# A change to a kernel

A Trainium2 kernel in Tile. Each change is traced through the code before it is run; then its result is given, and at the end why.

## The inputs

From the reference program:

~~~python
D_MODEL = 1024
BATCH = 1
SEQ = 256
DEPTH = 2
D_MIX = D_MODEL
D_CONV = D_MIX // 4
D_POOL = D_MIX // 4
D_ATTN = D_MIX // 2
N_HEADS = 4
HEAD_DIM = D_ATTN // (2 * N_HEADS)
V_DIM = 2 * HEAD_DIM
CONV_WIDTH = 31
POOL_WINDOWS = (2, 4, 8, 16)
N_POOL_GROUPS = len(POOL_WINDOWS)
POOL_GROUP_DIM = D_POOL // N_POOL_GROUPS
D_FF = 256 * ((8 * D_MODEL // 3 + 255) // 256)
D_IN = 2 * D_CONV + D_POOL + 3 * D_ATTN
Q_BLOCK = 128
NORM_EPS = 1e-6
kernel_name = "hybrid_conv_pool_diffattn_encoder"
_drawn_inputs = setup_inputs
def setup_inputs(seed: int = 0) -> dict:
    key = jax.random.key(seed)
    ks = iter(jax.random.split(key, 32))
    def nrm(shape, scale):
        return jax.random.normal(next(ks), shape, jnp.float32) * scale
    def gain(shape):
        return 1.0 + 0.02 * jax.random.normal(next(ks), shape, jnp.float32)
    L = DEPTH
    return {
        "x": nrm((BATCH, SEQ, D_MODEL), 1.0),
        "ffn1_norm": gain((L, D_MODEL)),
        "ffn1_w_gate": nrm((L, D_MODEL, D_FF), D_MODEL ** -0.5),
        "ffn1_w_up": nrm((L, D_MODEL, D_FF), D_MODEL ** -0.5),
        "ffn1_w_down": nrm((L, D_FF, D_MODEL), D_FF ** -0.5),
        "mix_norm": gain((L, D_MODEL)),
        "w_in": nrm((L, D_MODEL, D_IN), D_MODEL ** -0.5),
        "conv_dw": nrm((L, CONV_WIDTH, D_CONV), CONV_WIDTH ** -0.5),
        "conv_dw_bias": nrm((L, D_CONV), 0.02),
        "conv_ln_gain": gain((L, D_CONV)),
        "conv_ln_bias": nrm((L, D_CONV), 0.02),
        "pool_w": nrm((L, N_POOL_GROUPS, POOL_GROUP_DIM, POOL_GROUP_DIM), POOL_GROUP_DIM ** -0.5),
        "pool_scale": 1.0 + 0.1 * jax.random.normal(next(ks), (L, D_POOL), jnp.float32),
        "q_norm": gain((L, HEAD_DIM)),
        "k_norm": gain((L, HEAD_DIM)),
        "lambda_q1": nrm((L, HEAD_DIM), 0.1),
        "lambda_k1": nrm((L, HEAD_DIM), 0.1),
        "lambda_q2": nrm((L, HEAD_DIM), 0.1),
        "lambda_k2": nrm((L, HEAD_DIM), 0.1),
        "attn_subln": gain((L, V_DIM)),
        "w_out": nrm((L, D_MIX, D_MODEL), D_MIX ** -0.5),
        "ffn2_norm": gain((L, D_MODEL)),
        "ffn2_w_gate": nrm((L, D_MODEL, D_FF), D_MODEL ** -0.5),
        "ffn2_w_up": nrm((L, D_MODEL, D_FF), D_MODEL ** -0.5),
        "ffn2_w_down": nrm((L, D_FF, D_MODEL), D_FF ** -0.5),
        "post_norm": gain((L, D_MODEL)),
    }
def setup_inputs(seed=0):
    import zlib
    import numpy as np
    out = dict(_drawn_inputs(seed))
    spreads = {}
    factors = {'ffn1_norm': 3.661,
     'conv_dw_bias': 3.641,
     'conv_ln_gain': 6.276,
     'conv_ln_bias': 6.417,
     'q_norm': 4.612,
     'k_norm': 4.516,
     'attn_subln': 4.428,
     'ffn2_norm': 5.508}
    for name, (base, spread) in spreads.items():
        noise = np.random.default_rng([zlib.crc32(name.encode()), seed]).standard_normal(out[name].shape)
        drawn = base * np.exp(spread * noise) if base else spread * noise
        out[name] = __import__('jax').numpy.asarray(drawn.astype(out[name].dtype))
    for name, factor in factors.items():
        out[name] = (out[name] * factor).astype(out[name].dtype)
    return out
~~~

## The kernel

This version passes the check below. Lines that stand in the diff are not repeated here, as marked.

~~~python
# ... lines 1 to 5 stand in the diff
from concourse._compat import with_exitstack
F32 = mybir.dt.float32
F32R = mybir.dt.float32r
AF = mybir.ActivationFunctionType
ALU = mybir.AluOpType
AX = mybir.AxisListType
P = 128
SEQ = 256
D = 1024
FF = 2816
NFB = FF // P
DEPTH = 2
NH = 4
EPS = 1e-6
CW = 31
PADC = CW // 2
WINDOWS = (2, 4, 8, 16)
PPAD = 8
C_FFN1, C_MIX, C_FFN2, C_POST = 0, 8, 16, 24
C_DW = 32
C_DWB = C_DW + 2 * CW
C_LNG = C_DWB + 2
C_LNB = C_LNG + 2
C_PSC = C_LNB + 2
C_QG = C_PSC + 2
C_KG = C_QG + 1
C_SUB = C_KG + 1
NPAR = C_SUB + 1
PIECES_PER_LAYER = 2 * (NFB + NFB // 2) + 9 + 4
class WeightStream:
    LOOK = 5
    def __init__(self, nc, src, raw_pool, hi_pool, lo_pool):
        self.nc, self.src = nc, src
        self.raw_pool, self.hi_pool, self.lo_pool = raw_pool, hi_pool, lo_pool
        self.n = src.shape[0]
        self.ready = []
    def _issue(self):
        nc, i = self.nc, len(self.ready)
        raw = self.raw_pool.tile([P, 2048], F32, tag="raw", name=f"raw{i}")
        nc.sync.dma_start(raw, self.src[i])
        hi = self.hi_pool.tile([P, 2048], F32R, tag="hi", name=f"whi{i}")
        lo = self.lo_pool.tile([P, 2048], F32R, tag="lo", name=f"wlo{i}")
        for h in range(2):
            s = slice(h * 1024, h * 1024 + 1024)
            nc.scalar.copy(hi[:, s], raw[:, s])
            nc.vector.tensor_sub(lo[:, s], raw[:, s], hi[:, s].bitcast(F32))
        self.ready.append((hi, lo))
    def get(self, i):
        while len(self.ready) < min(self.n, i + self.LOOK):
            self._issue()
        return self.ready[i]
@with_exitstack
def trunk_kernel(
    ctx: ExitStack,
    tc: tile.TileContext,
    x_in: bass.AP,
    weights: bass.AP,
    params: bass.AP,
    pool_w: bass.AP,
    lambdas: bass.AP,
    post_rows: bass.AP,
    consts: bass.AP,
    out: bass.AP,
):
    nc = tc.nc
    cpool = ctx.enter_context(tc.tile_pool(name="cpool", bufs=1))
    rawp = ctx.enter_context(tc.tile_pool(name="rawp", bufs=2))
    hip = ctx.enter_context(tc.tile_pool(name="hip", bufs=5))
    lop = ctx.enter_context(tc.tile_pool(name="lop", bufs=5))
    slab = ctx.enter_context(tc.tile_pool(name="slab", bufs=31))
# ... lines 76 to 87 stand in the diff
        if scale is None:
            nc.scalar.copy(dst_hi, src)
            nc.vector.tensor_sub(dst_lo, src, dst_hi.bitcast(F32))
        else:
            nc.scalar.activation(dst_hi, src, AF.Copy, scale=scale)
            nc.vector.scalar_tensor_tensor(
                out=dst_lo, in0=src, scalar=scale, in1=dst_hi.bitcast(F32),
                op0=ALU.mult, op1=ALU.subtract,
            )
    def mm3(acc, a, b, first, last):
        nc.tensor.matmul(acc, lhsT=a[0], rhs=b[0], start=first, stop=False)
        nc.tensor.matmul(acc, lhsT=a[0], rhs=b[1], start=False, stop=False)
        nc.tensor.matmul(acc, lhsT=a[1], rhs=b[0], start=False, stop=last)
    x = [[cpool.tile([P, 512], F32, tag=f"x{t}{c}", name=f"x{t}{c}") for c in range(2)] for t in range(2)]
    for c in range(2):
        for t in range(2):
            nc.sync.dma_start(x[t][c], x_in[t * P:(t + 1) * P, c * 512:(c + 1) * 512])
    cst = cpool.tile([P, P + NH * 384 + 512], F32, tag="cst", name="cst")
    nc.scalar.dma_start(cst[:, :P], consts[:, :P])
    par = cpool.tile([P, DEPTH * NPAR], F32, tag="par", name="par")
    nc.scalar.dma_start(par, params)
    ident = cst[:, :P]
    def slope_dist(h, t):
        o = P + h * 384 + (1 - t) * P
        return cst[:, o:o + 256]
# ... lines 113 to 120 stand in the diff
    nc.gpsimd.memset(mhalf, -0.5)
    stream = WeightStream(nc, weights, rawp, hip, lop)
    stream.get(0)
    nc.gpsimd.dma_start(cst[:, P:], consts[:, P:])
    lam_in = slab_tile("lam_in", F32)
# ... lines 126 to 149 stand in the diff
            self.xT = [None] * 8
            self.ss = small.tile([P, 2, 2], F32, tag="ss", name=f"{name}_ss")
            if post is not None:
                self.ssg = small.tile([P, 2, 2], F32, tag="ssg", name=f"{name}_ssg")
# ... lines 154 to 160 stand in the diff
                        nc.tensor.transpose(
                            tr[:, j * 256 + t * P:j * 256 + (t + 1) * P], x[t][c][:, k * P:(k + 1) * P], ident)
                for j in range(2):
                    k = c * 4 + kp * 2 + j
                    s = slab_tile(f"{name}_xT{k}")
                    split(s[:, :256], s[:, 256:], tr[:, j * 256:(j + 1) * 256], self.gains[:, k:k + 1])
# ... lines 167 to 196 stand in the diff
                for c in range(2):
                    for t in range(2):
                        nc.vector.tensor_scalar(x[t][c], x[t][c], rp[:, t:t + 1], None, op0=ALU.mult)
    pos = [0]
    def next_piece():
        pos[0] += 1
        return stream.get(pos[0] - 1)
    def ffn(norm, name, on_chunk):
        hT = []
# ... lines 206 to 212 stand in the diff
            for half, ks in order:
                acc = (pg, pu)[half]
                for k in ks:
                    o = half * 1024 + k * P
                    mm3(acc[:, :SEQ], (wh[:, o:o + P], wl[:, o:o + P]), xT[k], k == 0, k == 7)
            if j == 0:
                norm.factor()
                rh = small.tile([P, 2], F32, tag="rh", name=f"{name}_rh")
                nc.vector.tensor_scalar(rh, norm.r, 0.5, None, op0=ALU.mult)
            t = tmp.tile([P, 2, SEQ], F32, tag="gu", name=f"{name}_t{j}", bufs=3)
            nc.vector.tensor_mul(t[:, 0], pg[:, :SEQ], norm.r_bc)
            nc.scalar.activation(t[:, 1], t[:, 0], AF.Silu)
            nc.vector.tensor_mul(t[:, 0], t[:, 1], pu[:, :SEQ])
            s = slab_tile(f"{name}_hT{j}")
            split(s[:, :256], s[:, 256:], t[:, 0])
            hT.append((s[:, :256], s[:, 256:]))
        acc = None
        for i in range(NFB // 2):
            wh, wl = next_piece()
            for half in range(2):
# ... lines 233 to 239 stand in the diff
                        o = (s % 4) * 512
                        h = tuple(v[:, t * P:(t + 1) * P] for v in hT[k])
                        mm3(acc[t], h, (wh[:, o:o + 512], wl[:, o:o + 512]), k == 0, k == NFB - 1)
                if s0 % NFB == NFB - 2:
                    for t in range(2):
                        nc.vector.scalar_tensor_tensor(
                            out=x[t][c], in0=acc[t], scalar=rh[:, t:t + 1], in1=x[t][c],
                            op0=ALU.mult, op1=ALU.add)
                    on_chunk(c)
    def mixer(l, norm, neg_lam, q_gain, sub_gain, on_chunk):
        name = f"mx{l}"
        xT = norm.xT
        yT = [None] * 8
        pw_raw = slab_tile(f"{name}_pwr", F32)[:, :256]
        nc.gpsimd.dma_start(pw_raw, pool_w[:, l * 256:(l + 1) * 256])
        pw = slab_tile(f"{name}_pw")
        split(pw[:, :256], pw[:, 256:], pw_raw)
        def gemm_T(acc, piece, half):
# ... lines 258 to 351 stand in the diff
            if g == 0:
                res = s2
                nc.gpsimd.tensor_tensor(
                    s4[64:, lo_c:hi_c], s2[64:, lo_c - 1:hi_c - 1], s2[64:, lo_c + 1:hi_c + 1], op=ALU.add)
                nc.gpsimd.tensor_copy(s2[64:, lo_c:hi_c], s4[64:, lo_c:hi_c])
            else:
                s8 = slab_tile(f"{name}_s8{g}", F32)[:, :W]
                s16 = slab_tile(f"{name}_s16{g}", F32)[:, :W]
                res = s8
                nc.gpsimd.tensor_tensor(s4[:, 2:W - 1], s2[:, 1:W - 2], s2[:, 3:W], op=ALU.add)
                nc.gpsimd.tensor_tensor(s8[:, 4:W - 3], s4[:, 2:W - 5], s4[:, 6:W - 1], op=ALU.add)
                nc.gpsimd.tensor_tensor(
                    s16[64:, lo_c:hi_c], s8[64:, lo_c - 4:hi_c - 4], s8[64:, lo_c + 4:hi_c + 4], op=ALU.add)
                nc.gpsimd.tensor_copy(s8[64:, lo_c:hi_c], s16[64:, lo_c:hi_c])
# ... lines 366 to 432 stand in the diff
        for g in range(2):
            nc.vector.tensor_sub(cv[g], cv[g], pm[:, :SEQ])
# ... lines 435 to 457 stand in the diff
            for c in range(2):
                for t in range(2):
                    for j in range(2):
                        ki = i * 2 + j
                        o = (j * 2 + c) * 512
                        h = tuple(a[:, t * P:(t + 1) * P] for a in yT[korder[ki]])
                        mm3(acc[t][c], h, (wh[:, o:o + 512], wl[:, o:o + 512]), ki == 0, ki == 7)
        for c in range(2):
            for t in range(2):
                nc.vector.tensor_add(x[t][c], x[t][c], acc[t][c])
            on_chunk(c)
    norm = Norm(pcol(0, C_FFN1, 8), "n0a")
    for c in range(2):
        norm.chunk(c)
    lam_p = slab_tile("lam_p", F32)[:, :256].rearrange("p (a b c) -> p a b c", a=DEPTH, b=2)
    lam_s = cpool.tile([P, DEPTH, 2], F32, tag="lam_s", name="lam_s")
    neg_lam = cpool.tile([P, DEPTH], F32, tag="neg_lam", name="neg_lam")
    derived = cpool.tile([P, DEPTH, 2], F32, tag="derived", name="derived")
    for l in range(DEPTH):
        linit = 0.8 - 0.6 * math.exp(-0.3 * l)
        nc.gpsimd.tensor_tensor(lam_p[:, l], lam_in[:, l, 0:4:2], lam_in[:, l, 1:4:2], op=ALU.mult)
        nc.vector.tensor_reduce(lam_s[:, l], lam_p[:, l], axis=AX.X, op=ALU.add)
        nc.scalar.activation(lam_s[:, l], lam_s[:, l], AF.Exp)
        nc.gpsimd.tensor_tensor(neg_lam[:, l:l + 1], lam_s[:, l, 1:2], lam_s[:, l, 0:1], op=ALU.subtract)
        nc.gpsimd.tensor_scalar(neg_lam[:, l:l + 1], neg_lam[:, l:l + 1], 1.0, -linit, op0=ALU.mult, op1=ALU.add)
        nc.gpsimd.tensor_scalar(derived[:, l, 0:1], pcol(l, C_QG), -0.125, 0.0, op0=ALU.mult, op1=ALU.add)
        nc.gpsimd.tensor_scalar(derived[:, l, 1:2], pcol(l, C_SUB), 1.0 - linit, 0.0, op0=ALU.mult, op1=ALU.add)
    gcomb = cpool.tile([P, 8], F32, tag="gcomb", name="gcomb")
    nc.gpsimd.tensor_tensor(gcomb, pcol(0, C_POST, 8), pcol(1, C_FFN1, 8), op=ALU.mult)
    for l in range(DEPTH):
        nxt = Norm(pcol(l, C_MIX, 8), f"n{l}m")
        ffn(norm, f"f{l}a", nxt.chunk)
        norm, nxt = nxt, Norm(pcol(l, C_FFN2, 8), f"n{l}b")
        post = load_post(l)
        mixer(l, norm, neg_lam[:, l:l + 1], derived[:, l, 0:1], derived[:, l, 1:2], nxt.chunk)
        norm = nxt
        if l + 1 < DEPTH:
            nxt = Norm(gcomb, f"n{l + 1}a", post=post)
            ffn(norm, f"f{l}b", nxt.chunk)
            norm = nxt
            continue
        ss = small.tile([P, 2, 2], F32, tag="ss", name="fin_ss")
# ... lines 500 to 511 stand in the diff
                nc.vector.scalar_tensor_tensor(
                    out=x[t][c], in0=x[t][c], scalar=r[:, t:t + 1], in1=post[:, c * 512:(c + 1) * 512],
# ... lines 514 to 520 stand in the diff
        u = wu.reshape(8, P, NFB, P).transpose(2, 1, 0, 3)
        gu = np.stack([g, u], axis=2).reshape(NFB, P, 2048)
        d = wd.reshape(NFB, P, 2, 512).transpose(2, 0, 1, 3).reshape(NFB // 2, 4, P, 512)
        return [gu, d.transpose(0, 2, 1, 3).reshape(NFB // 2, P, 2048)]
    def blocks(w, cols):
        b = [w[:, c:c + P].reshape(8, P, P).transpose(1, 0, 2).reshape(P, 1024) for c in cols]
        return np.concatenate(b, axis=1)[None]
    def nat(w):
        return w.reshape(2, 4, P, 512).transpose(0, 2, 1, 3).reshape(2, P, 2048)
    parts = []
    for l in range(DEPTH):
# ... lines 532 to 540 stand in the diff
    return np.concatenate(parts, axis=0)
def _pack_params(np, a):
    cols = []
    for l in range(DEPTH):
        for n in ("ffn1_norm", "mix_norm", "ffn2_norm", "post_norm"):
            cols.append(a[n][l].reshape(8, P).T)
        cols.append(a["conv_dw"][l].reshape(CW, 2, P).transpose(2, 1, 0).reshape(P, 2 * CW))
        for n in ("conv_dw_bias", "conv_ln_gain", "conv_ln_bias", "pool_scale"):
            cols.append(a[n][l].reshape(2, P).T)
        for n in ("q_norm", "k_norm"):
            cols.append(np.concatenate([a[n][l], a[n][l]])[:, None])
        cols.append(a["attn_subln"][l][:, None])
    return np.ascontiguousarray(np.concatenate(cols, axis=1))
def _pack_pool(np, a):
    w = np.zeros((P, DEPTH, 2, P), np.float32)
    for l in range(DEPTH):
        for g in range(4):
            o = (g % 2) * 64
            w[o:o + 64, l, g // 2, o:o + 64] = a["pool_w"][l, g]
    return w.reshape(P, DEPTH * 2 * P)
def _consts(np):
    ident = np.eye(P, dtype=np.float32)
    p = np.arange(P)[:, None]
    dist = np.abs(p - np.arange(384)[None, :] + P).astype(np.float32)
    sd = [dist * np.float32(2.0 ** (-8.0 * (h + 1) / NH)) for h in range(NH)]
    t = np.arange(SEQ)
    inv = []
    for g in range(2):
        m = np.zeros((P, SEQ), np.float32)
        for j in range(2):
            w = WINDOWS[g * 2 + j]
            cnt = np.clip(t + w // 2, 0, SEQ) - np.clip(t - w // 2, 0, SEQ)
            m[j * 64:(j + 1) * 64] = (1.0 / cnt).astype(np.float32)
        inv.append(m)
    return np.ascontiguousarray(np.concatenate([ident] + sd + inv, axis=1))
def kernel(**inputs):
    import numpy as np
    import concourse.bacc as bacc
    from concourse.bass_utils import run_bass_kernel_spmd
    a = {k: np.asarray(v) for k, v in inputs.items()}
    arrays = {
        "x": np.ascontiguousarray(a["x"].reshape(SEQ, D)),
        "weights": _pack_weights(np, a),
        "params": _pack_params(np, a),
        "pool_w": _pack_pool(np, a),
        "lambdas": np.ascontiguousarray(
            np.stack([a["lambda_q1"], a["lambda_k1"], a["lambda_q2"], a["lambda_k2"]], axis=1).reshape(-1)),
        "post_rows": np.ascontiguousarray(a["post_norm"]),
        "consts": _consts(np),
    }
    nc = bacc.Bacc("TRN2", target_bir_lowering=False, num_devices=1)
    args = []
    for name, v in arrays.items():
        args.append(nc.dram_tensor(f"in_{name}", v.shape, mybir.dt.from_np(v.dtype), kind="ExternalInput").ap())
    args.append(nc.dram_tensor("out_y", (SEQ, D), F32, kind="ExternalOutput").ap())
    with tile.TileContext(nc) as tc:
        trunk_kernel(tc, *args)
    r = run_bass_kernel_spmd(nc, [{f"in_{k}": v for k, v in arrays.items()}], core_ids=[0])
    return r.results[0]["out_y"].reshape(1, SEQ, D)
~~~

## The check

Each version is built for the chip and then run in the instruction-level simulator with its race detector on. The run must end, and the outputs must be finite and agree with the reference within bounds. A version can fail by a data race, a semaphore race, a deadlock, NaN or inf, wrong values, a read of memory that it has not written, or a refusal by the build. The simulator fills memory that was never written with NaN and refuses most reads of bytes that still belong to an earlier tile. Tile gives a tile its slot at its first write; tiles of one tag take their slots in the order in which the code first writes them, while other ready work may be reordered; a deadlock over slots is found when the kernel is built.

## Change 1, to the kernel above

~~~diff
--- before.py
+++ after.py
@@ -1,5 +1,5 @@
 import math
-from contextlib import ExitStack
+from contextlib import ExitStack, contextmanager
 import concourse.bass as bass
 import concourse.tile as tile
 from concourse import mybir
@@ -76,12 +76,8 @@
     tmp = ctx.enter_context(tc.tile_pool(name="tmp", bufs=2))
     small = ctx.enter_context(tc.tile_pool(name="small", bufs=4))
     ps = ctx.enter_context(tc.tile_pool(name="ps", bufs=2, space=bass.MemoryType.PSUM))
-    def mm_tile(name):
-        return ps.tile([P, 512], F32, tag="mm", bufs=4, name=name)
-    def tr_tile(name):
-        return ps.tile([P, 512], F32, tag="tr", bufs=2, name=name)
-    def mi_tile(name):
-        return ps.tile([P, 512], F32, tag="mi", bufs=2, name=name)
+    def bank(name):
+        return ps.tile([P, 512], F32, tag="bank", bufs=8, name=name)
     def slab_tile(name, dt=F32R):
         return slab.tile([P, 512], dt, tag="s", name=name)
     def split(dst_hi, dst_lo, src, scale=None):
@@ -113,8 +109,12 @@
     inv_cnt = [cst[:, P + NH * 384 + g * 256:P + NH * 384 + (g + 1) * 256] for g in range(2)]
     def pcol(l, c, n=1):
         return par[:, l * NPAR + c:l * NPAR + c + n]
-    ones = cpool.tile([P, P], F32, tag="ones", name="ones")
-    nc.gpsimd.memset(ones, 1.0)
+    mean_v = cpool.tile([P, 2], F32, tag="mean_v", name="mean_v")
+    nc.gpsimd.memset(mean_v, 1.0 / P)
+    half_mean = cpool.tile([P, 2], F32, tag="half_mean", name="half_mean")
+    nc.gpsimd.memset(half_mean, 0.0)
+    for c in range(2):
+        nc.gpsimd.memset(half_mean[c * 64:(c + 1) * 64, c:c + 1], 1.0 / 64.0)
     ones_ln = cpool.tile([P, P], F32, tag="ones_ln", name="ones_ln")
     nc.gpsimd.memset(ones_ln, 1.0 / 256.0)
     mhalf = cpool.tile([P, 32], F32, tag="mhalf", name="mhalf")
@@ -126,24 +126,26 @@
     nc.gpsimd.dma_start(lam_in, lambdas.partition_broadcast(P))
     lam_in = lam_in.rearrange("p (a b c) -> p a b c", a=DEPTH, b=4)
     zpad = [cpool.tile([P, SEQ + 2 * PADC], F32, tag=f"zpad{g}", name=f"zpad{g}") for g in range(2)]
-    upad = [cpool.tile([P, SEQ + 2 * PPAD], F32, tag=f"upad{g}", name=f"upad{g}") for g in range(2)]
+    upad = cpool.tile([P, 2, SEQ + 2 * PPAD], F32, tag="upad", name="upad")
     for z in zpad:
         nc.gpsimd.memset(z, 0.0)
-    for u in upad:
-        nc.gpsimd.memset(u, 0.0)
+    nc.gpsimd.memset(upad, 0.0)
     def load_post(l):
         t = cpool.tile([P, D], F32, tag="post", name=f"post{l}")
         nc.gpsimd.dma_start(t, post_rows[l].partition_broadcast(P))
         return t
     def rsqrt_small(dst, src, n):
         nc.gpsimd.tensor_tensor(dst, src, mhalf[:, :n], op=ALU.pow)
-    def bcast_rows(cols, name):
-        dg = tmp.tile([P, SEQ], F32, tag="diag", name=f"{name}_diag")
-        bc = mi_tile(f"{name}_bc")
+    def bcast_rows(dst, cols):
         for t in range(2):
-            nc.gpsimd.tensor_scalar(dg[:, t * P:(t + 1) * P], ident, cols[t], 0.0, op0=ALU.mult, op1=ALU.add)
-            nc.tensor.matmul(bc[:, t * P:(t + 1) * P], lhsT=ones, rhs=dg[:, t * P:(t + 1) * P], start=True, stop=True)
-        return bc
+            nc.tensor.matmul(dst[:, t * P:(t + 1) * P], lhsT=cols[:, t:t + 1].to_broadcast([P, P]), rhs=ident,
+                             start=True, stop=True)
+    @contextmanager
+    def later(n):
+        p = tc.cur_priority
+        tc.cur_priority = p + n
+        yield
+        tc.cur_priority = p
     class Norm:
         def __init__(self, gains, name, post=None):
             self.gains, self.name, self.post = gains, name, post
@@ -154,7 +156,7 @@
         def chunk(self, c):
             name = self.name
             for kp in range(2):
-                tr = tr_tile(f"{name}_tr{c}{kp}")
+                tr = bank(f"{name}_tr{c}{kp}")
                 for t in range(2):
                     for j in range(2):
                         k = kp * 2 + j
@@ -167,30 +169,29 @@
                     self.xT[k] = (s[:, :256], s[:, 256:])
             for t in range(2):
                 sq = tmp.tile([P, 512], F32, tag="sq", name=f"{name}_sq{c}{t}")
-                nc.scalar.activation(sq, x[t][c], AF.Square, accum_out=self.ss[:, t, c:c + 1])
+                nc.scalar.activation(sq, x[t][c], AF.Square, scale=1.0 / 32.0, accum_out=self.ss[:, t, c:c + 1])
                 if self.post is not None:
                     nc.vector.tensor_mul(x[t][c], x[t][c], self.post[:, c * 512:(c + 1) * 512])
                     sq = tmp.tile([P, 512], F32, tag="sq", name=f"{name}_sqg{c}{t}")
-                    nc.scalar.activation(sq, x[t][c], AF.Square, accum_out=self.ssg[:, t, c:c + 1])
+                    nc.scalar.activation(sq, x[t][c], AF.Square, scale=1.0 / 32.0, accum_out=self.ssg[:, t, c:c + 1])
         def factor(self):
             name = self.name
-            ms = small.tile([P, 2], F32, tag="ms", name=f"{name}_ms")
+            m = small.tile([P, 2], F32, tag="m", name=f"{name}_m")
             r = small.tile([P, 2], F32, tag="r", name=f"{name}_r")
-            nc.vector.tensor_add(ms, self.ss[:, :, 0], self.ss[:, :, 1])
-            nc.vector.tensor_scalar(ms, ms, 1.0 / D, EPS, op0=ALU.mult, op1=ALU.add)
-            rsqrt_small(r, ms, 2)
-            if self.post is not None:
-                rp = r
-                msg = small.tile([P, 2], F32, tag="msg", name=f"{name}_msg")
-                r = small.tile([P, 2], F32, tag="r2", name=f"{name}_r2")
-                nc.vector.tensor_add(msg, self.ssg[:, :, 0], self.ssg[:, :, 1])
-                nc.vector.tensor_mul(msg, msg, rp)
-                nc.vector.tensor_mul(msg, msg, rp)
-                nc.vector.tensor_scalar(msg, msg, 1.0 / D, EPS, op0=ALU.mult, op1=ALU.add)
-                rsqrt_small(r, msg, 2)
-                nc.vector.tensor_mul(r, r, rp)
-            self.r = r
-            bc = bcast_rows([r[:, t:t + 1] for t in range(2)], name)
+            nc.vector.scalar_tensor_tensor(
+                out=m, in0=self.ss[:, :, 0], scalar=EPS, in1=self.ss[:, :, 1], op0=ALU.add, op1=ALU.add)
+            if self.post is None:
+                rsqrt_small(r, m, 2)
+            else:
+                rp = small.tile([P, 2], F32, tag="rp", name=f"{name}_rp")
+                m2 = small.tile([P, 2], F32, tag="m2", name=f"{name}_m2")
+                nc.vector.tensor_add(m2, self.ssg[:, :, 0], self.ssg[:, :, 1])
+                nc.vector.scalar_tensor_tensor(out=m2, in0=m, scalar=EPS, in1=m2, op0=ALU.mult, op1=ALU.add)
+                rsqrt_small(r, m2, 2)
+                rsqrt_small(rp, m, 2)
+            self.r, self.m = r, m
+            bc = bank(f"{name}_bc")
+            bcast_rows(bc, r)
             self.r_bc = cpool.tile([P, SEQ], F32, tag="r_bc", name=f"{name}_rbc", bufs=2)
             nc.scalar.copy(self.r_bc, bc[:, :SEQ])
             if self.post is not None:
@@ -206,7 +207,7 @@
         xT = norm.xT
         for j in range(NFB):
             wh, wl = next_piece()
-            pg, pu = mm_tile(f"{name}_g{j}"), mm_tile(f"{name}_u{j}")
+            pg, pu = bank(f"{name}_g{j}"), bank(f"{name}_u{j}")
             order = [(0, range(8)), (1, range(8))]
             if j == 0:
                 order = [(0, range(4)), (1, range(4)), (0, range(4, 8)), (1, range(4, 8))]
@@ -233,7 +234,7 @@
                 s0 = i * 4 + half * 2
                 c = s0 // NFB
                 if s0 % NFB == 0:
-                    acc = [mm_tile(f"{name}_d{c}{t}") for t in range(2)]
+                    acc = [bank(f"{name}_d{c}{t}") for t in range(2)]
                 for t in range(2):
                     for s in (s0, s0 + 1):
                         k = s % NFB
@@ -258,94 +259,143 @@
             wh, wl = piece
             for k in range(8):
                 o = half * 1024 + k * P
-                mm3(acc[:, :SEQ], (wh[:, o:o + P], wl[:, o:o + P]), xT[k], k == 0, k == 7)
-        def gemm_nat(nm):
-            acc = [mm_tile(f"{name}_{nm}{t}") for t in range(2)]
-            for i in range(2):
-                wh, wl = next_piece()
-                for kk in range(4):
-                    for t in range(2):
-                        k = i * 4 + kk
-                        h = tuple(v[:, t * P:(t + 1) * P] for v in xT[k])
-                        mm3(acc[t], h, (wh[:, kk * 512:(kk + 1) * 512], wl[:, kk * 512:(kk + 1) * 512]), k == 0, k == 7)
-            return acc
+                mm3(acc, (wh[:, o:o + P], wl[:, o:o + P]), xT[k], k == 0, k == 7)
         for g in range(2):
             pc = next_piece()
-            pa, pg = mm_tile(f"{name}_ca{g}"), mm_tile(f"{name}_cg{g}")
-            gemm_T(pa, pc, 0)
-            gemm_T(pg, pc, 1)
+            pa = bank(f"{name}_ca{g}")
+            gemm_T(pa[:, :SEQ], pc, 0)
+            gemm_T(pa[:, SEQ:], pc, 1)
             if g == 0:
                 norm.factor()
-                r = norm.r
-                r2 = small.tile([P, 2], F32, tag="r2d", name=f"{name}_r2d")
-                nc.vector.tensor_mul(r2, r, r)
-                nc.vector.tensor_scalar(r2, r2, 1.0 / 64.0, None, op0=ALU.mult)
+                em = small.tile([P, 2, 4], F32, tag="em", name=f"{name}_em")
+                nc.vector.tensor_scalar(em, norm.m.unsqueeze(2).to_broadcast([P, 2, 4]), EPS, None, op0=ALU.mult)
             t = tmp.tile([P, 2, SEQ], F32, tag="gu", name=f"{name}_ct{g}", bufs=3)
-            nc.vector.tensor_mul(t[:, 0], pg[:, :SEQ], norm.r_bc)
-            nc.scalar.activation(t[:, 0], t[:, 0], AF.Sigmoid)
-            nc.vector.tensor_mul(t[:, 1], pa[:, :SEQ], norm.r_bc)
+            nc.vector.tensor_mul(t, pa.rearrange("p (a b) -> p a b", a=2),
+                                 norm.r_bc.unsqueeze(1).to_broadcast([P, 2, SEQ]))
+            nc.scalar.activation(t[:, 1], t[:, 1], AF.Sigmoid)
             nc.gpsimd.tensor_tensor(zpad[g][:, PADC:PADC + SEQ], t[:, 0], t[:, 1], op=ALU.mult)
         qkT = []
-        for which, nm in enumerate("qk"):
-            acc = gemm_nat(nm)
-            gain = q_gain if which == 0 else pcol(l, C_KG)
-            nat = []
-            for t in range(2):
-                sq = tmp.tile([P, 512], F32, tag="sq", name=f"{name}_{nm}sq{t}")
-                nc.scalar.activation(sq, acc[t], AF.Square)
-                raw = slab_tile(f"{name}_{nm}raw{t}", F32)
-                nc.scalar.copy(raw, acc[t])
-                f = small.tile([P, 8], F32, tag="qkf", name=f"{name}_{nm}f{t}")
-                nc.vector.tensor_reduce(f, sq.rearrange("p (a b) -> p a b", b=64), axis=AX.X, op=ALU.add)
-                nc.vector.tensor_scalar(f, f, r2[:, t:t + 1], EPS, op0=ALU.mult, op1=ALU.add)
-                f2 = small.tile([P, 8], F32, tag="qkf2", name=f"{name}_{nm}g{t}")
-                rsqrt_small(f2, f, 8)
-                nc.vector.tensor_scalar(f2, f2, r[:, t:t + 1], None, op0=ALU.mult)
-                n = slab_tile(f"{name}_{nm}n{t}", F32)
-                nc.gpsimd.tensor_tensor(
-                    n.rearrange("p (a b) -> p a b", b=64), raw.rearrange("p (a b) -> p a b", b=64),
-                    f2.unsqueeze(2).to_broadcast([P, 8, 64]), op=ALU.mult)
-                nat.append(n)
-            hT = []
-            for hp in range(2):
-                tr = tr_tile(f"{name}_{nm}tr{hp}")
+        def qk(h):
+            pc = next_piece()
+            pa = bank(f"{name}_qk{h}")
+            gemm_T(pa[:, :SEQ], pc, 0)
+            gemm_T(pa[:, SEQ:], pc, 1)
+            sq = tmp.tile([P, 512], F32, tag="sq", name=f"{name}_qksq{h}")
+            nc.scalar.activation(sq, pa, AF.Square)
+            n = slab_tile(f"{name}_qkn{h}", F32)
+            nc.scalar.activation(n[:, :SEQ], pa[:, :SEQ], AF.Copy, scale=q_gain)
+            nc.scalar.activation(n[:, SEQ:], pa[:, SEQ:], AF.Copy, scale=pcol(l, C_KG))
+            bc = bank(f"{name}_qkbc{h}")
+            for t in range(2):
+                for w in range(2):
+                    nc.tensor.matmul(bc[:, t * 4 + w * 2:t * 4 + w * 2 + 2],
+                                     lhsT=sq[:, w * SEQ + t * P:w * SEQ + (t + 1) * P], rhs=half_mean,
+                                     start=True, stop=True)
+            f = small.tile([P, 8], F32, tag="qkf", name=f"{name}_qkf{h}")
+            nc.vector.tensor_add(f, bc[:, :8], em.rearrange("p a b -> p (a b)"))
+            rsqrt_small(f, f, 8)
+            fb = slab_tile(f"{name}_qkfb{h}", F32)
+            nc.scalar.copy(fb.rearrange("p (a b) -> p a b", b=64), f.unsqueeze(2).to_broadcast([P, 8, 64]))
+            for t in range(2):
+                for w in range(2):
+                    nc.tensor.matmul(bc[:, w * SEQ + t * P:w * SEQ + (t + 1) * P],
+                                     lhsT=fb[:, (t * 2 + w) * P:(t * 2 + w + 1) * P],
+                                     rhs=ident, start=True, stop=True)
+            nc.vector.tensor_mul(n, n, bc)
+            hi, lo = slab_tile(f"{name}_qkh{h}"), slab_tile(f"{name}_qkl{h}")
+            split(hi, lo, n)
+            qkT.append(((hi[:, :SEQ], lo[:, :SEQ]), (hi[:, SEQ:], lo[:, SEQ:])))
+        attn = {}
+        def softmax(h):
+            qT, kT = qkT[h]
+            aT = [slab_tile(f"{name}_ah{h}"), slab_tile(f"{name}_al{h}")]
+            pT = bank(f"{name}_aT{h}")
+            sm = small.tile([P, 2, 2], F32, tag="sm", name=f"{name}_sm{h}")
+            mx = small.tile([P, 2, 2], F32, tag="mx", name=f"{name}_mx{h}")
+            es = [slab_tile(f"{name}_e{h}{t}", F32).rearrange("p (a b) -> p a b", a=2) for t in range(2)]
+            scs = [bank(f"{name}_sc{h}{c}") for c in range(2)]
+            for t in range(2):
+                for c in range(2):
+                    rows = slice(c * 64, c * 64 + 64)
+                    mm3(scs[c][:, t * SEQ:(t + 1) * SEQ],
+                        tuple(a[rows, t * P:(t + 1) * P] for a in qT),
+                        tuple(a[rows, :] for a in kT), True, True)
+                for c in range(2):
+                    e = es[t][:, c]
+                    nc.vector.tensor_tensor_reduce(
+                        out=e, in0=scs[c][:, t * SEQ:(t + 1) * SEQ], in1=slope_dist(h, t), scale=1.0,
+                        scalar=3.0e38, op0=ALU.add, op1=ALU.min, accum_out=mx[:, t, c:c + 1])
+                    nc.scalar.activation(
+                        e, e, AF.Exp, bias=mx[:, t, c:c + 1], scale=-1.0, accum_out=sm[:, t, c:c + 1])
+            w = small.tile([P, 2], F32, tag="w1", name=f"{name}_w1{h}")
+            nc.vector.reciprocal(w, sm[:, :, 1])
+            nc.vector.scalar_tensor_tensor(out=w, in0=sm[:, :, 0], scalar=neg_lam, in1=w, op0=ALU.mult, op1=ALU.mult)
+            for t in range(2):
+                e = es[t]
+                nc.vector.scalar_tensor_tensor(
+                    out=e[:, 0], in0=e[:, 1], scalar=w[:, t:t + 1], in1=e[:, 0], op0=ALU.mult, op1=ALU.add)
+                for kt in range(2):
+                    nc.tensor.transpose(
+                        pT[:, kt * 256 + t * P:kt * 256 + (t + 1) * P], e[:, 0, kt * P:(kt + 1) * P], ident)
+            split(aT[0], aT[1], pT)
+            attn[h] = aT, sm
+        def attn_out(h):
+            aT, sm = attn[h]
+            es2 = small.tile([P, 2], F32, tag="es2", name=f"{name}_es2{h}")
+            nc.vector.scalar_tensor_tensor(
+                out=es2, in0=sm[:, :, 0], scalar=EPS, in1=sm[:, :, 0], op0=ALU.mult, op1=ALU.mult)
+            po = bank(f"{name}_o{h}")
+            for kt in range(2):
+                mm3(po[:, :SEQ], tuple(a[:, h * P:(h + 1) * P] for a in v[kt]),
+                    tuple(a[:, kt * 256:(kt + 1) * 256] for a in aT), kt == 0, kt == 1)
+            o = slab_tile(f"{name}_osb{h}", F32).rearrange("p (a b) -> p a b", a=2)
+            nc.scalar.activation(o[:, 0], po[:, :SEQ], AF.Square)
+            nc.scalar.activation(o[:, 1], po[:, :SEQ], AF.Copy, scale=sub_gain)
+            for t in range(2):
+                nc.tensor.matmul(po[:, t * 2:t * 2 + 2], lhsT=o[:, 0, t * P:(t + 1) * P], rhs=mean_v,
+                                 start=True, stop=True)
+            f = small.tile([P, 2], F32, tag="of", name=f"{name}_of{h}")
+            nc.vector.tensor_add(f, po[:, 0:4:2], es2)
+            rsqrt_small(f, f, 2)
+            bcast_rows(po[:, SEQ:], f)
+            nc.vector.tensor_mul(o[:, 0], o[:, 1], po[:, SEQ:])
+            s = slab_tile(f"{name}_ya{h}")
+            split(s[:, :256], s[:, 256:], o[:, 0])
+            yT[4 + h] = (s[:, :256], s[:, 256:])
+        qk(0)
+        qk(1)
+        softmax(0)
+        qk(2)
+        softmax(1)
+        qk(3)
+        softmax(2)
+        acc = [bank(f"{name}_v{t}") for t in range(2)]
+        for i in range(2):
+            wh, wl = next_piece()
+            for kk in range(4):
                 for t in range(2):
-                    for j in range(2):
-                        h = hp * 2 + j
-                        nc.tensor.transpose(
-                            tr[:, j * 256 + t * P:j * 256 + (t + 1) * P], nat[t][:, h * P:(h + 1) * P], ident)
-                for j in range(2):
-                    s = slab_tile(f"{name}_{nm}T{hp * 2 + j}")
-                    split(s[:, :256], s[:, 256:], tr[:, j * 256:(j + 1) * 256], gain)
-                    hT.append((s[:, :256], s[:, 256:]))
-            qkT.append(hT)
-        qT, kT = qkT
-        pc = next_piece()
-        for g in range(2):
-            pp = mm_tile(f"{name}_pp{g}")
-            gemm_T(pp, pc, g)
-            nc.vector.tensor_mul(upad[g][:, PPAD:PPAD + SEQ], pp[:, :SEQ], norm.r_bc)
-        acc = gemm_nat("v")
+                    k = i * 4 + kk
+                    h = tuple(a[:, t * P:(t + 1) * P] for a in xT[k])
+                    mm3(acc[t], h, (wh[:, kk * 512:(kk + 1) * 512], wl[:, kk * 512:(kk + 1) * 512]), k == 0, k == 7)
         v = []
         for t in range(2):
             hi, lo = slab_tile(f"{name}_vh{t}"), slab_tile(f"{name}_vl{t}")
-            split(hi, lo, acc[t], r[:, t:t + 1])
+            split(hi, lo, acc[t], norm.r[:, t:t + 1])
             v.append((hi, lo))
-        cv = []
-        for g in range(2):
-            a = tmp.tile([P, SEQ], F32, tag="cacc", name=f"{name}_cacc{g}")
-            for i in range(CW):
-                w = pcol(l, C_DW + g * CW + i)
-                src = zpad[g][:, i:i + SEQ]
-                if i == 0:
-                    nc.vector.tensor_scalar(a, src, w, pcol(l, C_DWB + g), op0=ALU.mult, op1=ALU.add)
-                else:
-                    nc.vector.scalar_tensor_tensor(out=a, in0=src, scalar=w, in1=a, op0=ALU.mult, op1=ALU.add)
-            cv.append(a)
-        for g in range(2):
-            lo_c, hi_c = PPAD, PPAD + SEQ
-            u = upad[g]
-            W = SEQ + 2 * PPAD
+        softmax(3)
+        for h in range(NH):
+            attn_out(h)
+        pc = next_piece()
+        pp = bank(f"{name}_pp")
+        for g in range(2):
+            gemm_T(pp[:, g * SEQ:(g + 1) * SEQ], pc, g)
+        W = SEQ + 2 * PPAD
+        lo_c, hi_c = PPAD, PPAD + SEQ
+        nc.vector.tensor_mul(upad[:, :, lo_c:hi_c], pp.rearrange("p (a b) -> p a b", a=2),
+                             norm.r_bc.unsqueeze(1).to_broadcast([P, 2, SEQ]))
+        ds = []
+        for g in range(2):
+            u = upad[:, g]
             s2 = slab_tile(f"{name}_s2{g}", F32)[:, :W]
             s4 = slab_tile(f"{name}_s4{g}", F32)[:, :W]
             nc.gpsimd.tensor_tensor(s2[:, 1:W], u[:, 0:W - 1], u[:, 1:W], op=ALU.add)
@@ -366,67 +416,27 @@
             d = slab_tile(f"{name}_pd{g}", F32)[:, :SEQ]
             nc.gpsimd.tensor_tensor(d, res[:, lo_c:hi_c], inv_cnt[g], op=ALU.mult)
             nc.gpsimd.tensor_tensor(d, d, u[:, lo_c:hi_c], op=ALU.subtract)
-            ds = slab_tile(f"{name}_pds{g}")
-            split(ds[:, :256], ds[:, 256:], d)
-            po = mi_tile(f"{name}_po{g}")
-            mm3(po[:, :SEQ], (pw[:, g * P:(g + 1) * P], pw[:, 256 + g * P:256 + (g + 1) * P]), (ds[:, :256], ds[:, 256:]), True, True)
+            q = slab_tile(f"{name}_pds{g}")
+            split(q[:, :256], q[:, 256:], d)
+            ds.append((q[:, :256], q[:, 256:]))
+        for g in range(2):
+            po = bank(f"{name}_po{g}")
+            mm3(po[:, :SEQ], (pw[:, g * P:(g + 1) * P], pw[:, 256 + g * P:256 + (g + 1) * P]), ds[g], True, True)
             s = slab_tile(f"{name}_yp{g}")
             split(s[:, :256], s[:, 256:], po[:, :SEQ], pcol(l, C_PSC + g))
             yT[2 + g] = (s[:, :256], s[:, 256:])
-        for h in range(NH):
-            aT = [slab_tile(f"{name}_ah{h}"), slab_tile(f"{name}_al{h}")]
-            pT = tr_tile(f"{name}_aT{h}")
-            rs = small.tile([P, 2], F32, tag="rs", name=f"{name}_rs{h}")
-            for t in range(2):
-                sc = mi_tile(f"{name}_sc{h}{t}")
-                e = slab_tile(f"{name}_e{h}{t}", F32).rearrange("p (a b) -> p a b", a=2)
-                mx = small.tile([P, 2], F32, tag="mx", name=f"{name}_mx{h}{t}")
-                sm = small.tile([P, 2], F32, tag="sm", name=f"{name}_sm{h}{t}")
-                for c in range(2):
-                    rows = slice(c * 64, c * 64 + 64)
-                    mm3(sc[:, c * 256:(c + 1) * 256],
-                        tuple(a[rows, t * P:(t + 1) * P] for a in qT[h]),
-                        tuple(a[rows, :] for a in kT[h]), True, True)
-                    nc.vector.tensor_tensor_reduce(
-                        out=e[:, c], in0=sc[:, c * 256:(c + 1) * 256], in1=slope_dist(h, t), scale=1.0,
-                        scalar=3.0e38, op0=ALU.add, op1=ALU.min, accum_out=mx[:, c:c + 1])
-                    nc.scalar.activation(
-                        e[:, c], e[:, c], AF.Exp, bias=mx[:, c:c + 1], scale=-1.0, accum_out=sm[:, c:c + 1])
-                rc = small.tile([P, 2], F32, tag="rc", name=f"{name}_rc{h}{t}")
-                nc.vector.reciprocal(rc, sm)
-                nc.vector.tensor_copy(rs[:, t:t + 1], rc[:, 0:1])
-                w = small.tile([P, 1], F32, tag="w1", name=f"{name}_w1{h}{t}")
-                nc.vector.tensor_mul(w, sm[:, 0:1], rc[:, 1:2])
-                nc.vector.tensor_mul(w, w, neg_lam)
-                nc.vector.scalar_tensor_tensor(
-                    out=e[:, 0], in0=e[:, 1], scalar=w, in1=e[:, 0], op0=ALU.mult, op1=ALU.add)
-                for kt in range(2):
-                    nc.tensor.transpose(
-                        pT[:, kt * 256 + t * P:kt * 256 + (t + 1) * P], e[:, 0, kt * P:(kt + 1) * P], ident)
-            split(aT[0], aT[1], pT)
-            po = mi_tile(f"{name}_o{h}")
-            for kt in range(2):
-                mm3(po[:, :SEQ], tuple(a[:, h * P:(h + 1) * P] for a in v[kt]),
-                    tuple(a[:, kt * 256:(kt + 1) * 256] for a in aT), kt == 0, kt == 1)
-            o = slab_tile(f"{name}_osb{h}", F32).rearrange("p (a b) -> p a b", a=2)
-            nc.scalar.activation(o[:, 0], po[:, :SEQ], AF.Square)
-            nc.scalar.activation(o[:, 1], po[:, :SEQ], AF.Copy, scale=sub_gain)
-            pm = mi_tile(f"{name}_om{h}")
-            ms = small.tile([P, 2], F32, tag="oms", name=f"{name}_oms{h}")
-            for t in range(2):
-                nc.tensor.matmul(pm[:, t * 2:t * 2 + 2], lhsT=o[:, 0, t * P:(t + 1) * P], rhs=ones[:, :2], start=True, stop=True)
-            f = small.tile([P, 2], F32, tag="of", name=f"{name}_of{h}")
-            nc.vector.tensor_mul(f, rs, rs)
-            nc.vector.tensor_mul(f, f, pm[:, 0:4:2])
-            nc.vector.tensor_scalar(f, f, 1.0 / P, EPS, op0=ALU.mult, op1=ALU.add)
-            rsqrt_small(ms, f, 2)
-            nc.vector.tensor_mul(ms, ms, rs)
-            bc = bcast_rows([ms[:, t:t + 1] for t in range(2)], f"{name}_o{h}")
-            nc.vector.tensor_mul(o[:, 0], o[:, 1], bc[:, :SEQ])
-            s = slab_tile(f"{name}_ya{h}")
-            split(s[:, :256], s[:, 256:], o[:, 0])
-            yT[4 + h] = (s[:, :256], s[:, 256:])
-        pm = mi_tile(f"{name}_cm")
+        cv = []
+        for g in range(2):
+            a = tmp.tile([P, SEQ], F32, tag="cacc", name=f"{name}_cacc{g}")
+            for i in range(CW):
+                w = pcol(l, C_DW + g * CW + i)
+                src = zpad[g][:, i:i + SEQ]
+                if i == 0:
+                    nc.vector.tensor_scalar(a, src, w, pcol(l, C_DWB + g), op0=ALU.mult, op1=ALU.add)
+                else:
+                    nc.vector.scalar_tensor_tensor(out=a, in0=src, scalar=w, in1=a, op0=ALU.mult, op1=ALU.add)
+            cv.append(a)
+        pm = bank(f"{name}_cm")
         for g in range(2):
             nc.tensor.matmul(pm[:, :SEQ], lhsT=ones_ln, rhs=cv[g], start=g == 0, stop=g == 1)
         sqs = []
@@ -435,23 +445,22 @@
             sq = tmp.tile([P, SEQ], F32, tag="csq", name=f"{name}_csq{g}")
             nc.scalar.activation(sq, cv[g], AF.Square)
             sqs.append(sq)
-        pv = mi_tile(f"{name}_cvar")
+        pv = bank(f"{name}_cvar")
         for t in range(2):
             for g in range(2):
                 nc.tensor.matmul(pv[:, t * 2:t * 2 + 2], lhsT=sqs[g][:, t * P:(t + 1) * P], rhs=ones_ln[:, :2],
                                  start=g == 0, stop=g == 1)
         var = small.tile([P, 2], F32, tag="cv", name=f"{name}_var")
-        rstd = small.tile([P, 2], F32, tag="cr", name=f"{name}_rstd")
-        nc.vector.tensor_scalar(var, pv[:, 0:4:2], 1.0, EPS, op0=ALU.mult, op1=ALU.add)
-        rsqrt_small(rstd, var, 2)
-        bc = bcast_rows([rstd[:, t:t + 1] for t in range(2)], f"{name}_c")
-        for g in range(2):
-            nc.vector.tensor_mul(cv[g], cv[g], bc[:, :SEQ])
+        nc.vector.tensor_scalar(var, pv[:, 0:4:2], EPS, None, op0=ALU.add)
+        rsqrt_small(var, var, 2)
+        bcast_rows(pv, var)
+        for g in range(2):
+            nc.vector.tensor_mul(cv[g], cv[g], pv[:, :SEQ])
             nc.scalar.activation(cv[g], cv[g], AF.Silu, bias=pcol(l, C_LNB + g), scale=pcol(l, C_LNG + g))
             s = slab_tile(f"{name}_yc{g}")
             split(s[:, :256], s[:, 256:], cv[g])
             yT[g] = (s[:, :256], s[:, 256:])
-        acc = [[mm_tile(f"{name}_w{t}{c}") for c in range(2)] for t in range(2)]
+        acc = [[bank(f"{name}_w{t}{c}") for c in range(2)] for t in range(2)]
         korder = WOUT_ORDER
         for i in range(4):
             wh, wl = next_piece()
@@ -500,12 +509,12 @@
         def last_chunk(c):
             for t in range(2):
                 sq = tmp.tile([P, 512], F32, tag="sq", name=f"fin_sq{c}{t}")
-                nc.scalar.activation(sq, x[t][c], AF.Square, accum_out=ss[:, t, c:c + 1])
+                nc.scalar.activation(sq, x[t][c], AF.Square, scale=1.0 / 32.0, accum_out=ss[:, t, c:c + 1])
         ffn(norm, f"f{l}b", last_chunk)
         ms = small.tile([P, 2], F32, tag="ms", name="fin_ms")
         r = small.tile([P, 2], F32, tag="r", name="fin_r")
-        nc.vector.tensor_add(ms, ss[:, :, 0], ss[:, :, 1])
-        nc.vector.tensor_scalar(ms, ms, 1.0 / D, EPS, op0=ALU.mult, op1=ALU.add)
+        nc.vector.scalar_tensor_tensor(
+            out=ms, in0=ss[:, :, 0], scalar=EPS, in1=ss[:, :, 1], op0=ALU.add, op1=ALU.add)
         rsqrt_small(r, ms, 2)
         for t in range(2):
             for c in range(2):
@@ -514,7 +523,7 @@
                     op0=ALU.mult, op1=ALU.mult)
                 (nc.sync if c == 0 else nc.scalar).dma_start(
                     out[t * P:(t + 1) * P, c * 512:(c + 1) * 512], x[t][c])
-WOUT_ORDER = (2, 3, 0, 1, 4, 5, 6, 7)
+WOUT_ORDER = (4, 5, 6, 7, 2, 3, 0, 1)
 def _pack_weights(np, a):
     def ffn(wg, wu, wd):
         g = wg.reshape(8, P, NFB, P).transpose(2, 1, 0, 3)
@@ -532,9 +541,9 @@
         parts += ffn(a["ffn1_w_gate"][l], a["ffn1_w_up"][l], a["ffn1_w_down"][l])
         w = a["w_in"][l]
         parts += [blocks(w, (0, 256)), blocks(w, (128, 384))]
-        parts += [nat(w[:, 768:1280]), nat(w[:, 1280:1792])]
+        parts += [blocks(w, (768 + h * P, 1280 + h * P)) for h in range(NH)]
+        parts += [nat(w[:, 1792:2304])]
         parts += [blocks(w, (512, 640))]
-        parts += [nat(w[:, 1792:2304])]
         wo = a["w_out"][l].reshape(8, P, 2, 512)[list(WOUT_ORDER)]
         parts.append(wo.reshape(4, 2, P, 2, 512).transpose(0, 2, 1, 3, 4).reshape(4, P, 2048))
         parts += ffn(a["ffn2_w_gate"][l], a["ffn2_w_up"][l], a["ffn2_w_down"][l])
~~~

### Trace

1. Hunks in order.
- Imports `contextmanager`; `later` is defined and never called.
- PSUM tags `mm`(4), `tr`(2), `mi`(2) merge into `bank`, bufs=8, each tile [128,512] fp32.
- `ones` goes; `mean_v` and `half_mean` [128,2] arrive; `upad` becomes one [128,2,272] tile.
- `bcast_rows(dst, cols)` uses a broadcast `lhsT` against `ident`.
- `Norm`: Square with scale 1/32; `factor` rewritten with tags `m`, `rp`, `m2`.
- `ffn`: tiles come from `bank`.
- `mixer`: conv halves share `pa`; new `qk`, `softmax`, `attn_out`; pool and conv move after attention; `pv` is reused for the broadcast.
- Final norm rescaled; `WOUT_ORDER` and the `w_in` packing reordered.

2. Piece order. Packed: 2 conv, 4 qk, 2 `nat` v, 1 pool, which is 9, then 4 of `w_out`. `next_piece` is called in the order conv×2, `qk(0..3)`, v×2, pool, out×4. This matches the `9 + 4` in `PIECES_PER_LAYER`. `wo` is permuted by the same `WOUT_ORDER` that `korder` reads.

3. Norm algebra. (x/32)² summed over 1024 columns is the mean, so `m` = ms + EPS. With `post`, the old factor was rp·rsqrt(msg·rp² + EPS) = rsqrt(msg + EPS·m), which is `m2`. `rp` is still written before the kept `tensor_scalar(x, x, rp...)`. For q and k: raw·r·rsqrt(mean·r² + EPS) = raw·rsqrt(mean + EPS·m), and `em` = EPS·m. For attention: o·rs·rsqrt(rs²·mean + EPS) = o·rsqrt(mean + EPS·sm0²), which is `es2`. `w` = sm0·neg_lam/sm1 as before. All four agree.

4. Layout in `qk`. The small matmuls write `bc` column t·4 + w·2 + c, partition = token; `em` flattened has t at stride 4, so it lines up. `fb` repeats column a of `f` 64 times, so block (t·2+w)·128 holds f[t·4+w·2] then f[t·4+w·2+1]. With `rhs=ident` the output is lhsT transposed: partition = feature, column = token, at w·256 + t·128, matching `n`. Gains are per partition, packed twice over 64. Correct.

5. `bcast_rows`: out[i,j] = Σ_k cols[k,t]·ident[k,j] = cols[j,t]. The partition step is kept and the free step is 0. The Trainium skill does not say whether a zero step is legal for the stationary operand, so a refusal stays possible here.

6. PSUM written-bits. The Trainium skill ("PSUM — Partial Sum Buffer") states that a first matmul clears the bits of its whole bank but not the data. In `pa` the group on `[:, :SEQ]` reaches k == 7 before the group on `[:, SEQ:]` starts, provided matmuls of one tile keep written order; the interleaving risk closes only on that. In `scs[c]`, `po`, `bc`, `pv` the later `start=True` write either follows a finished group or overwrites columns already read (`tensor_add(f, bc[:, :8], ...)` feeds `fb`, which feeds the overwrite). `po[:, 0:4]` is overwritten by matmuls that need `o[:, 0]`; the `o[:, 1]` read is on the same tile and is tracked by Tile.

7. Row tiles. The same page says different row tiles must not write one bank together. Rows 0–63 go to `scs[0]` and rows 64–127 to `scs[1]`, two live tiles. Closed by `scs = [bank(...) for c in range(2)]`.

8. Bank slots. Peak per function: `ffn` up 2 plus `bc`; `ffn` down 2 `acc` plus `tr`; `softmax` 3; `w_out` 4 plus `tr`. No bank lives past its function except `acc` under `on_chunk`. Eight suffice.

9. Small tags, bufs=4. `sm`: four live until `attn_out`, exactly 4 slots; `attn_out(0)` needs no fifth. `mx`, `w1`, `qkf`, `es2`, `of` are short-lived. Tag `sq` (bufs=2) in `qk` is freed by the four small matmuls.

10. Slab tag `s`, bufs=31. Does the live set exceed 31 in write order? On entry to the mixer: `xT` 8 (now live until `pp`), `pw` 1, so 9; `pw_raw` frees after its split. `lam_in` and `lam_p` are free once the lambda loop has run.
- `qk(0)`: n, fb, hi, lo; hi and lo stay: 11. `qk(1)`: 13.
- `softmax(0)`: `es` 2, `aT` 2, peak 17; qk0 and `es` free: 13.
- `qk(2)` 15, `softmax(1)` 15, `qk(3)` peak 19 then 17, `softmax(2)` peak 21 then 17 (9 + aT 6 + qk3 2).
- v adds 4: 21. `softmax(3)` peak 25, then 21.
- `attn_out(h)`: +o, +s, −aT 2, −o; ends at 9 + 4 = 13 with v freed.
- After `pp` `xT` frees: 5. Pool g=1 takes s2, s4, s8, s16, d, q: under 15. `w_out` holds 8 `yT` and the next 8 `xT`.
The peak is 25 of 31. In `ffn`, 8 + 22 = 30 is unchanged.

11. Step 10 ignores the startup. `lam_p` is written in code after the first `xT` tiles, and later `s` tiles follow it; this order is untouched by the diff, and `lam_p` depends only on the `lam_in` DMA.

12. Weight stream. `LOOK = 5` with 5 `hi` and `lo` slots: piece i+4 is issued while piece i is live, and each piece is consumed in the function that fetches it. No piece is held across a later fetch beyond that.

13. New operands. `half_mean` memsets start at partitions 0 and 64, on GpSimd, after a full memset of the same tile. All GpSimd operands (`f`, `var`, `m`, `t`, `upad`) are SBUF; `rsqrt_small(f, f, 8)` is in place with identical ranges, and `mhalf` has 32 columns. Each vector op has at most one PSUM input: `tensor_mul(t, pa, r_bc)`, `tensor_mul(n, n, bc)`, `tensor_add(f, po, es2)`. `split(hi, lo, n)` is [128,512] on both sides. Transposes keep fp32.

14. Reads before writes. `upad` pads come from the memset, and the middle 8:264 is written for both g. `norm.m` is set in `factor` before `em`. `v` is a closure name bound before `attn_out` runs; the `h` tuple in the v loop is rebound by `for h in range(NH)`. `r`, `r2`, `ones` have no printed reader left. The left-out lines all stand in the diff. `bc[:, :8]`, `po[:, 0:4:2]` and `pv[:, :SEQ]` are written first.

15. Space. SBUF loses `ones` (512 B) and `diag` (2 KiB). PSUM stays 8 banks.

16. Weighing. No fault is certain. The possible ones, ranked: refusal of the zero-step `lhsT`, then a slot or bank ordering fault in the merged `bank` tag. The riskiest new access is the two groups sharing `pa`, closed by `gemm_T(pa[:, :SEQ], pc, 0)` finishing before `gemm_T(pa[:, SEQ:], pc, 1)` on one tile. The forecast is a pass.

Verdict before the run: it passes the check (chance of passing: 69 in 100).

### Result

The version passed the check.

## Why change 1 passed

A near version failed with a data race:

~~~text
PsumBankConflict: PSUM bank conflict (core 0): PE WRITE(mx0_sc00_2377) and the earlier PE WRITE(mx0_sc00_2377) both use PSUM bank 1, partitions 0-31, and nothing orders them: the earlier instruction is PE instruction #1563 and engine PE is only synchronized with PE instructions through #1556. PSUM collision: two Tensor Engine matmuls from different row tiles (stationary operands at SBUF partitions 0 and 64, tiling mode 64x128) write the same PSUM bank quadrant (partitions 0-127 and 0-127) without ordering. The PE array runs different row tiles of one tiling mode concurrently; on trn2 this is NRT error 1004 (PSUM_COLLISION) at 4 or more fp32 columns per matmul and silently wrong sums at 1-2 c [cut]
~~~

From that version to this one:

~~~diff
--- before.py
+++ after.py
@@ -313,20 +313,19 @@
             sm = small.tile([P, 2, 2], F32, tag="sm", name=f"{name}_sm{h}")
             mx = small.tile([P, 2, 2], F32, tag="mx", name=f"{name}_mx{h}")
-            es = []
-            for t in range(2):
-                sc = bank(f"{name}_sc{h}{t}")
-                e = slab_tile(f"{name}_e{h}{t}", F32).rearrange("p (a b) -> p a b", a=2)
-                es.append(e)
+            es = [slab_tile(f"{name}_e{h}{t}", F32).rearrange("p (a b) -> p a b", a=2) for t in range(2)]
+            scs = [bank(f"{name}_sc{h}{c}") for c in range(2)]
+            for t in range(2):
                 for c in range(2):
                     rows = slice(c * 64, c * 64 + 64)
-                    mm3(sc[:, c * 256:(c + 1) * 256],
+                    mm3(scs[c][:, t * SEQ:(t + 1) * SEQ],
                         tuple(a[rows, t * P:(t + 1) * P] for a in qT),
                         tuple(a[rows, :] for a in kT), True, True)
                 for c in range(2):
+                    e = es[t][:, c]
                     nc.vector.tensor_tensor_reduce(
-                        out=e[:, c], in0=sc[:, c * 256:(c + 1) * 256], in1=slope_dist(h, t), scale=1.0,
+                        out=e, in0=scs[c][:, t * SEQ:(t + 1) * SEQ], in1=slope_dist(h, t), scale=1.0,
                         scalar=3.0e38, op0=ALU.add, op1=ALU.min, accum_out=mx[:, t, c:c + 1])
                     nc.scalar.activation(
-                        e[:, c], e[:, c], AF.Exp, bias=mx[:, t, c:c + 1], scale=-1.0, accum_out=sm[:, t, c:c + 1])
+                        e, e, AF.Exp, bias=mx[:, t, c:c + 1], scale=-1.0, accum_out=sm[:, t, c:c + 1])
             w = small.tile([P, 2], F32, tag="w1", name=f"{name}_w1{h}")
             nc.vector.reciprocal(w, sm[:, :, 1])
~~~

The most fragile place is the score matmuls in `softmax`. `rows = slice(c * 64, c * 64 + 64)` puts the operands at partitions 0 and 64, which are two row tiles. The deciding rule is in the Trainium skill ("PSUM — Partial Sum Buffer"): different row tiles must not write one bank at once, and software must order them. The message agrees, including error 1004 at 4 or more columns; these matmuls write 256.

`scs = [bank(f"{name}_sc{h}{c}") for c in range(2)]` keeps it right. Each row tile has its own bank, and the two `t` halves of a bank come from the same row tile.

The near version allocated `sc = bank(f"{name}_sc{h}{t}")` and issued both `mm3(sc[:, c * 256:(c + 1) * 256], ...)` back to back. The message names that tile, `mx0_sc00_2377`, written with stationary operands at partitions 0 and 64 into bank 1 with nothing ordering the two writes.

The kernel before the change also shared one `sc` bank between both `c`. There the `tensor_tensor_reduce` read of `sc` stood between the two `mm3` calls, so the second group likely waited on a vector read that itself waited on the first group (not run in isolation). Moving the reduce into a second `for c` loop removed that wait. The simulator pass settles nothing about the chip.

The trace in hindsight. The forecast was right. Step 7 decided it, with the right rule and the right closing line. The slab recount gives the same 9, 13, 17, 21 and peak 25 of 31. Step 16 misranked the risk: it named the two groups sharing `pa`, while the near version broke at the row tiles of step 7, and no step asked what had ordered the shared `sc` bank before the change. Step 6 rested on an assumed order of matmuls within one tile. The result settles that doubt, the zero-step `lhsT` of step 5 and the merged `bank` slots for the build and simulator only; on the chip, not run.

To carry over. When matmuls take operands from different partition ranges (here 0 and 64), check that each row tile writes its own PSUM bank, or that something orders the writes to a shared one. When a loop around them is split or reordered, check whether a read that stood between them was what ordered them.
